# A change to a kernel

A Trainium2 kernel in raw Bass. Each change is traced through the code before it is run; then its result is given, and at the end why.

## The inputs

From the reference program:

~~~python
D_MODEL = 1024
BATCH = 1
SEQ = 512
DEPTH = 1
CHUNK = 64
N_META = 16
DN_HEADS = 8
DN_DK = 128
DN_DV = 256
DN_CONV = 4
DN_QK = DN_HEADS * DN_DK
DN_V = DN_HEADS * DN_DV
SB_HEADS = 8
SB_DH = 128
SB_W = SB_HEADS * SB_DH
SB_BLOCK = 128
D_FF = -(-8 * D_MODEL // (3 * 256)) * 256
PROJ_WIDTH = 2 * DN_QK + 2 * DN_V + 2 * DN_HEADS + 3 * SB_W + 2 * D_MODEL
RMS_EPS = 1e-6
L2_EPS = 1e-6
DEPTH_2 = 2
N_MIXERS = 3
GRID_W = 64
EPS = 1e-6
N_HEADS = 16
HEAD_DIM = D_MODEL // N_HEADS
N_KV_HEADS = 4
Q_BLOCK = 128
ROPE_THETA = 10000.0
HY_ORDER = 2
HY_EMB_DIM = 33
HY_FILTER_WIDTH = 64
HY_FAST_DECAY = 0.3
HY_SLOW_DECAY = 1.5
HY_TARGET = 1e-2
S5_GROUP = 16
S5_GROUPS = D_MODEL // S5_GROUP
S5_STATE = 64
S5_DT_MIN = 1e-3
S5_DT_MAX = 1e-1
D_FF_2 = 2816
_drawn_inputs = setup_inputs
def setup_inputs(seed=0):
    out = dict(first_inputs(seed))
    for name, value in second_inputs(seed + 1).items():
        if name != "x":
            out[name + "_2"] = value
    return out
def setup_inputs(seed=0):
    import zlib
    import numpy as np
    out = dict(_drawn_inputs(seed))
    spreads = {}
    factors = {'norm_mix_gain': 3.544,
     'dn_out_norm_gain': 7.885,
     'sb_q_norm_gain': 8.0,
     'sb_k_norm_gain': 8.0,
     'norm_ffn_gain': 3.778,
     'norm1_g_2': 5.568,
     'norm2_g_2': 8.0,
     'final_g_2': 2.96,
     'attn_q_gain_2': 8.0,
     'attn_k_gain_2': 8.0,
     'hy_conv_b_2': 5.709,
     'hy_f_b1_2': 4.761,
     'hy_f_b2_2': 3.686,
     'hy_f_freq_2': 8.0,
     'ffn_conv_b_2': 8.0}
    for name, (base, spread) in spreads.items():
        noise = np.random.default_rng([zlib.crc32(name.encode()), seed]).standard_normal(out[name].shape)
        drawn = base * np.exp(spread * noise) if base else spread * noise
        out[name] = __import__('jax').numpy.asarray(drawn.astype(out[name].dtype))
    for name, factor in factors.items():
        out[name] = (out[name] * factor).astype(out[name].dtype)
    return out
~~~

## The kernel

This version passes the check below. Parts that the changes do not touch are left out, as marked.

~~~python
from contextlib import ExitStack
import numpy as np
import concourse.bass as bass
from concourse import mybir
F32 = mybir.dt.float32
F32R = mybir.dt.float32r
ALU = mybir.AluOpType
ACT = mybir.ActivationFunctionType
AX = mybir.AxisListType
ds = bass.ds
P = 128
D = 1024
KD = D // P
SEQ = 512
# ... lines 15 to 17 left out
NT = SEQ // P
# ... lines 19 to 52 left out
def tables():
# ... lines 54 to 84 left out
    by_parity = np.concatenate([t[0::2], t[1::2]])
# ... lines 86 to 98 left out
def build(nc, A, out, stop=None):
    ctx = ExitStack()
    with ctx:
# ... lines 102 to 128 left out
        ident, triu, tril, pair_ones, vis_neg, dup0, dup1, rot = (square[:, n * P:(n + 1) * P] for n in range(8))
# ... lines 130 to 140 left out
        def cols(name, n, count):
# ... lines 142 to 182 left out
        S = fresh("S", HEADS, DV)
# ... lines 184 to 190 left out
        for g in range(2):
            group.append(dict(
# ... lines 193 to 200 left out
                sm=fresh(f"sm{g}", 8, G4)))
# ... lines 202 to 250 left out
        U = fresh("U", 3 * KD, SEQ)
        ZL = at("ZL", [KD, SEQ], work, dtype=F32R)
        ZH = at("ZH", [KD, SEQ], work + KD * SEQ, dtype=F32R)
        UP_AT = here[0]
        UP = fresh("UP", 2, SEQ + 2)
        PM = fresh("PM", 2, NT, SEQ)
        XZ = fresh("XZ", 4, SEQ)
        AS = fresh("AS", SEQ)
        YT = at("YT", [2, SEQ], UP_AT)
# ... lines 260 to 271 left out
        YF = fresh("YF", 2, 4, SEQ)
        ZK = fresh("ZK", NT, SEQ)
# ... lines 274 to 276 left out
        KP = fresh("KP", 2, 4, SEQ)
        YB = fresh("YB", 4, SEQ)
        assert here[0] <= hn_at - KD * T
        OUT = at("OUT", [NT, D], work)
        ps = ctx.enter_context(nc.psum_tensor("ps", [P, 8, 512], F32))
# ... lines 282 to 321 left out
        y_conv, y_f, y_ab, y_pm, y_n, y_rn = sem("y_conv"), sem("y_f"), sem("y_ab"), sem("y_pm"), sem("y_n"), sem("y_rn")
        y_t, y_tc, y_k, y_kc, y_kp = sem("y_t"), sem("y_tc"), sem("y_k"), sem("y_kc"), sem("y_kp")
        y_dft, y_zc, y_x, y_cb, y_y, y_inv, y_z = sem("y_dft"), sem("y_zc"), sem("y_x"), sem("y_cb"), sem("y_y"), sem("y_inv"), sem("y_z")
# ... lines 325 to 327 left out
        class Gemm:
# ... lines 329 to 361 left out
            def buf(self, t):
                return (self.f0 + t) % 2
# ... lines 364 to 403 left out
        def pe_tile(pe, gm, i, r, m, x, wide_t=False, ready=None):
            t = 2 * r + m
            b = gm.buf(t)
# ... lines 407 to 443 left out
        hy_out = Gemm(w_cols(A["hy_w_out_2"][0], 0), 4, KD)
# ... lines 445 to 447 left out
        def taken(eng, gm, i, t):
            eng.wait_ge(acc_free[gm.buf(t)], i * (gm.turn // 2) + gm.freed(t))
        def acc_in(eng, gm, i, t):
            eng.wait_ge(acc_ready, i * (2 * R) + gm.ready(t))
            return gm.buf(t)
# ... lines 453 to 492 left out
        def norm_add(dve, u, k):
# ... lines 494 to 496 left out
            dve.tensor_tensor(x, x, ps[:, 1 + k % 2 * 2, :], ALU.add).then_inc(n_add, 1)
        def norm_dve(dve, u, x, gain, n, shift=None):
            hi_all, lo_all, y_all = normed(n)
            def lo(k):
                dve.wait_ge(n_hi, KD * u + k + 1)
                y = y_all[:, k, :]
                if shift:
                    ins = dve.scalar_tensor_tensor(lo_all[:, k, :], y, shift(k), hi_all[:, k, :], ALU.add, ALU.subtract)
                else:
                    ins = dve.tensor_tensor(lo_all[:, k, :], y, hi_all[:, k, :], ALU.subtract)
# ... lines 507 to 532 left out
        def pe_gemm_pair(pe, gm, x, ready=None, after=None):
# ... lines 534 to 537 left out
            for i, slabs in turns:
                for u, r, m in gm.units(len(slabs)):
                    t, q = u // 2, u % 2
                    b = gm.buf(t)
# ... lines 542 to 556 left out
        def pool_split(pool, gm):
            for i, slabs in turns_of(gm):
                seen = set()
                for u, r, m in gm.units(len(slabs)):
                    if r not in seen:
                        pool.wait_ge(slot_full[gm.slot(r)], i * (16 * gm.parts * R // 2) + gm.full(r))
                        seen.add(r)
                    w, hi, lo = gm.view(r)[:, :, m * P:(m + 1) * P], gm.half(u, 0), gm.half(u, 1)
                    first, second = slice(0, gm.mid), slice(gm.mid, gm.kt)
# ... lines 566 to 569 left out
                    pool.tensor_tensor(lo[:, first, :], w[:, first, :], hi[:, first, :], ALU.subtract).then_inc(split_first, 1)
# ... lines 571 to 573 left out
                    pool.tensor_tensor(lo[:, second, :], w[:, second, :], hi[:, second, :], ALU.subtract).then_inc(split_ready, 1)
        def split_tile(eng, x, hi, lo):
            eng.tensor_copy(hi, x)
            eng.drain()
            return eng.tensor_tensor(lo, x, hi, ALU.subtract)
# ... lines 579 to 581 left out
                return ps[:, b, 0:n]
            c -= SEQ
            return ps[:, b + 1 + c // 416, c % 416:c % 416 + n]
        def sb_cols(x, t):
            return x[:, SB_AT[t]:SB_AT[t] + SEQ - SB_Q[t]]
# ... lines 587 to 593 stand in the diff
        one = lambda ap: ap.rearrange("(j k) -> j k", j=1)
        POOL_SMALL, ACT_SMALL = 16, 16
        def load_rows(eng, done, name, src, twice=False):
            r, n = ROWS[name]
            w = src.shape[-1]
            eng.dma_start(prow[r % P:r % P + n, r // P, 0:w], src).then_inc(done, 16)
            if twice:
                eng.dma_start(prow[r % P:r % P + n, r // P, w:2 * w], src).then_inc(done, 16)
# ... lines 602 to 622 left out
        def ada_dve(dve, i, c):
# ... lines 624 to 626 left out
            for h in range(2):
# ... lines 628 to 631 left out
                else:
# ... lines 633 to 635 left out
                    ins = dve.scalar_tensor_tensor(ads[:, j % 2, :] if k == KD - 1 else acc, w, scale, acc, ALU.mult, ALU.add)
# ... lines 637 to 646 left out
        def _(sp):
# ... lines 648 to 650 left out
            done = []
            for gm in plan:
# ... lines 653 to 669 left out
                if gm is hy_out:
# ... lines 671 to 674 left out
                    sp.wait_ge(y_dft, 2 * UNITS)
                done += [gm.last(r) for r in range(gm.nslab)]
                turns, rest = gm.nslab // R, gm.nslab % R
                for r in range(min(R, gm.nslab)):
                    if gm.s0 + r >= 2:
                        sp.wait_ge(split_ready, done[gm.s0 + r - 2])
                    if gm is hy_out and r == 1:
                        sp.wait_ge(y_inv, UNITS * NT)
# ... lines 683 to 698 left out
        def _(pool):
# ... lines 700 to 725 left out
            pool.tensor_tensor(wabl[:, :, :], wab[:, :, :], wabh[:, :, :], ALU.subtract).then_inc(wab_split, 1)
# ... lines 727 to 767 left out
            def filter_in(u):
                half_d = slice(u % 2 * SEQ, (u % 2 + 1) * SEQ)
# ... lines 770 to 772 left out
            def k_parts(u, f):
                pool.wait_ge(y_kc, 2 * u + f + 1)
                if u:
                    pool.wait_ge(y_cb, 4 * (u - 1) + 2 * f + 2)
                ce, co, se, so = (KS[:, n, :] for n in range(4))
                pool.tensor_tensor(KP[:, f, 0, :], ce, co, ALU.add)
# ... lines 779 to 794 stand in the diff
            filter_in(1)
            k_parts(0, 0)
            k_parts(0, 1)
            y_parts(0, 0)
            pool.wait_ge(y_pm, 2 * NT)
            filter_in(2)
            for u in range(UNITS):
                if u:
# ... lines 803 to 811 stand in the diff
            for gm in (hy_out, fc_in[1], fc_out[1]):
                pool_split(pool, gm)
        @block.tensor
        def _(pe):
# ... lines 816 to 823 left out
            for k in range(KD):
                if k >= 2:
                    pe.wait_ge(t_done, 2 * (k - 1))
                for n in range(NT):
                    mm = pe.transpose(ps[:, k % 2, n * P:(n + 1) * P], xt[:, n, k * P:(k + 1) * P], ident)
                mm.then_inc(t_ready, 1)
                pe.transpose(ps[:, 2 + k % 2, 0:META], mt[:, k * P:(k + 1) * P], ident[0:META, 0:META])\
# ... lines 831 to 834 left out
            for n in range(PT):
                mm = pe.transpose(ps[:, 4 + n // 4, n % 4 * P:(n % 4 + 1) * P], prow[:, n, :], ident)
# ... lines 837 to 851 left out
            for n in range(NT + 1):
                m, c0 = (P, META + n * P) if n < NT else (META, 0)
                pe.transpose(ps[0:m, 6, n * 16:(n + 1) * 16], abT[:, c0:c0 + m], ident[0:16, 0:16])
            pe.matmul(ps[:, 7, 0:16], ones[0:1, :], abrow[:, :], start=True, stop=True).then_inc(ab_ready, 1)
            def v_turn(i, t):
# ... lines 857 to 860 left out
                for c in range(NT):
                    mm = pe.transpose(ps[:, 6, c * P:(c + 1) * P], src[:, META + c * P:META + (c + 1) * P], ident)
                mm.then_inc(vt_ready, 1)
                pe.transpose(ps[0:META, 7, 0:P], src[:, 0:META], ident).then_inc(vt_ready, 1)
# ... lines 865 to 889 left out
            for h in range(HEADS):
                mm = pe.transpose(ps[0:m, 3 + h // 4, h % 4 * P:(h % 4 + 1) * P], KC[:, h, 0:m], ident)
            mm.then_inc(m_pe, 1)
            for l in range(4):
                pe.wait_ge(m_dve, 4 + 3 * l)
                for h in range(HEADS):
                    mm = pe.matmul(ps[0:m, 0, h * m:(h + 1) * m], mlm[:, h, :], my[:, h, :] if l else ident[0:m, 0:m],
# ... lines 897 to 915 left out
            with pe.Fori(0, NT) as c:
# ... lines 917 to 933 left out
                for l in range(LEVELS):
                    for g in range(2):
# ... lines 936 to 941 left out
                        for h in range(G4):
                            mm = pe.matmul(ps[:, b, h * P:(h + 1) * P], G["lm"][:, l % 2, h, :],
                                           G["y"][:, h, :] if l else ident, start=True, stop=True)
                        mm.then_inc(E["prod"], 1)
                        if l == 0:
                            for h in range(G4):
                                mm = pe.transpose(ps[:, b + 1, h * P:(h + 1) * P], G["k"][:, h, :], ident)
# ... lines 949 to 1018 left out
            def sv_turn(t):
# ... lines 1020 to 1023 left out
                pe.transpose(ps[:, 7, 0:P], NSQ[:, t % 2, T - P:T], ident).then_inc(sv_t, 1)
# ... lines 1025 to 1109 left out
            def q_part(n, bank, ks):
                gm, t, _ = GQ_TILES[n]
                if ks[0] == 0:
                    pe.wait_ge(split_first, gm.u0 + t + 1)
                    if n < AHEAD:
                        pe.wait_ge(acc_free[gm.buf(t)], gm.free(t))
                    else:
                        pe.wait_ge(a_done, n)
                for k in ks:
# ... lines 1119 to 1123 left out
                if ks[-1] == KD - 1:
                    mm.then_inc(acc_ready, 1)
            def v_turn_over(t):
                taken(pe, gq_v, 0, t)
                for c in range(NT):
                    mm = pe.transpose(ps[:, 4 + t, c * P:(c + 1) * P], PTB[:, 0, 0, t, c * P:(c + 1) * P], ident)
                mm.then_inc(sv_t, 1)
            def scores(e):
# ... lines 1132 to 1136 left out
                for s in range(2):
                    x = slice(s * HD, (s + 1) * HD)
                    mm = pe.matmul(ps[:, e % 2 * 2 + s, :], QG[x, p, q * P:(q + 1) * P], KDUP[x, p // 2, :], start=True, stop=True)
                mm.then_inc(a_s, 1)
            def turn_over(e):
                for s in range(2):
# ... lines 1143 to 1146 left out
                    for kt in range(NT):
                        mm = pe.transpose(ps[:, 4 + s, kt * P:(kt + 1) * P], PB[:, e % 2, s, kt * P:(kt + 1) * P], ident)
                    mm.then_inc(a_t, 1)
            def weighted(p):
# ... lines 1151 to 1153 left out
                for kt in range(NT):
                    for s in range(2):
                        x = slice(s * HD, (s + 1) * HD)
# ... lines 1157 to 1169 left out
            q_part(2, 2 * gq_q.buf(0), range(KD))
            k_dup(1)
            k_dup(2)
            q_part(3, 2 * gq_q.buf(1), range(4))
            qk_sum(2)
            k_dup(3)
            q_part(3, 2 * gq_q.buf(1), range(4, KD))
# ... lines 1177 to 1210 left out
            even_odd = lambda x, n: x.rearrange("p (h i e) -> p e h i", e=2, h=2)[:, n // 2, n % 2, :]
            def filter_tile(u, t, b):
                if t == 0:
                    pe.wait_ge(y_am, 1)
                    pe.wait_ge(y_w, 48 * (u + 1))
                for s in range(2):
                    mm = pe.matmul(ps[:, b + s, :], even_odd(A1[:, 1 - s, :], t), W3[:, :], start=True, stop=True)
                mm.then_inc(y_f, 1)
# ... lines 1219 to 1223 left out
            for i, slabs in turns_of(hy_in):
                for r in slabs:
                    for m in range(2):
# ... lines 1227 to 1231 left out
                        if n + 1 in FILTER_AT:
# ... lines 1233 to 1235 left out
                            filter_tile(0, t, 4 + t % 2 * 2)
                        if n == FILTER_FROM + 2 * NT:
                            filter_norm(0, 6)
            def turn_in(u):
                if u < 2:
                    pe.wait_ge(y_conv, (u + 1) * NT)
                else:
                    pe.wait_ge(y_z, (u - 1) * NT)
# ... lines 1244 to 1253 stand in the diff
                    pe.wait_ge(y_kc, 2 * u + 1)
                else:
                    pe.wait_ge(y_pm, (u + 1) * NT)
                    if u >= 2:
                        pe.wait_ge(y_rn, u + 1)
                        pe.wait_ge(y_z, (u - 1) * NT)
                fs = slice(f * P, (f + 1) * P)
# ... lines 1261 to 1265 left out
            def z_transform(u, f, norm=None):
                if f:
                    pe.wait_ge(y_x, 2 * u + 1)
                else:
                    pe.wait_ge(y_tc, (u + 1) * NT)
                    if u in (1, 2):
                        pe.wait_ge(y_pm, (u + 2) * NT)
                fs = slice(f * P, (f + 1) * P)
                for s in range(2):
                    for t in range(NT):
                        mm = pe.matmul(ps[:, 4 + s * 2 + t // 2, :], t_fwd[:, s, t, fs], ZK[:, t, :],
                                       start=t % 2 == 0, stop=t % 2 == 1)
                    if s == 0 and norm:
                        filter_norm(norm, 2)
                mm.then_inc(y_dft, 1)
            def filters(u):
# ... lines 1282 to 1292 stand in the diff
                                   start=f + s == 0, stop=f + s == 2)
                return mm
            def inverse(u):
                pe.wait_ge(y_y, 2 * u + 2)
                if u + 2 < UNITS:
                    pe.wait_ge(y_pm, (u + 2) * NT + 1)
                else:
                    pe.wait_ge(y_kc, 2 * UNITS)
                for c in range(NT):
                    if c >= 2 and u + 2 < UNITS:
                        pe.wait_ge(y_z, u * NT + c - 1)
                    for e in range(2):
                        for f in range(2):
                            mm = y_products(ps[:, c % 2 if u + 2 < UNITS else c, e * SEQ // 2:(e + 1) * SEQ // 2], c, e, f)
                    mm.then_inc(y_inv, 1)
            pe.wait_ge(y_pm, NT)
            turn_in(0)
            pe.wait_ge(table_full, 32)
            pe.wait_ge(y_rn, 1)
            taken(pe, hy_in, 2, 2 * R - 1)
            taken(pe, hy_in, 2, 2 * R - 2)
            k_transform(0, 0)
            z_transform(0, 0)
            k_transform(0, 1)
            pe.wait_ge(y_kc, 2)
            filter_tile(1, 0, 0)
            filter_tile(1, 1, 2)
            z_transform(0, 1)
            pe.wait_ge(y_pm, NT + 1)
            filter_tile(1, 2, 0)
            pe.wait_ge(y_pm, NT + 2)
            filter_tile(1, 3, 2)
            for u in range(UNITS - 1):
                if u:
                    z_transform(u, 0, u + 1)
                k_transform(u + 1, 0)
                if u:
                    z_transform(u, 1)
                k_transform(u + 1, 1)
# ... lines 1332 to 1337 stand in the diff
                else:
                    z_transform(u + 1, 0)
# ... lines 1340 to 1354 stand in the diff
            norm_pe(pe, 6)
            for n in range(NT):
                for h in range(2):
                    pe.wait_ge(n_out, 6 * KD + (KD if n else 4 * (h + 1)))
                    if n >= 1:
                        pe.wait_ge(f_out, 2 * n + h - 1)
                    for k in range(4):
                        mm = pe.transpose(ps[:, 4 + h, k * P:(k + 1) * P], HS[:, 4 * h + k, n * P:(n + 1) * P], ident)
                    mm.then_inc(f_t, 1)
        @block.scalar
        def _(act):
# ... lines 1366 to 1378 left out
            for part in range(2):
                for name, src in (("gq", A["attn_q_gain_2"]), ("gk", A["attn_k_gain_2"])):
                    r = ROWS[name][0]
                    act.dma_start(prow[r % P:r % P + 1, r // P, part * HD:(part + 1) * HD], src).then_inc(act_small_in, 16)
# ... lines 1383 to 1391 left out
            def conv_in(gm, i, t):
                b = acc_in(act, gm, i, t)
                act.activation(split(xpad[:, t % 2, 3:3 + T]), half(2 * b), ACT.Copy).then_inc(acc_free[b], 1)
# ... lines 1395 to 1401 left out
            act.activation(split(abT[:, :]), half(4, 16), ACT.Copy).then_inc(ab_l, 1)
# ... lines 1403 to 1428 left out
            with act.Fori(0, NT) as c:
# ... lines 1430 to 1437 left out
                for g in range(2):
                    G, E, b = group[g], chunk[g], 4 * g
                    act.activation(G["dt"][:, :, :], G["dt"][:, :, :], ACT.Exp, bias=zero, scale=1.0)
                    act.activation(G["sm"][:, 2:4, :], G["sm"][:, 0:2, :], ACT.Exp, bias=zero, scale=1.0).then_inc(E["expd"], 1)
                for l in range(1, LEVELS):
                    for g in range(2):
                        G, E, b = group[g], chunk[g], 4 * g
                        act.wait_ge(E["prod"], c * LEVELS + l + 1)
                        act.activation(G["lp"][:, 1, :, :], ps[:, b, :].rearrange("p (h n) -> p h n", h=G4), ACT.Copy)\
                            .then_inc(E["pcopy"], 1)
                for g in range(2):
                    G, E, b = group[g], chunk[g], 4 * g
                    act.wait_ge(E["wt"], c + 1)
                    act.activation(G["x"][:, :, :], ps[:, b, :].rearrange("p (h n) -> p h n", h=G4), ACT.Copy, scale=-1.0)\
                        .then_inc(E["nw"], 1)
                for g in range(2):
                    G, E, b = group[g], chunk[g], 4 * g
                    act.wait_ge(E["vn"], c + 1)
                    act.activation(G["lp"][:, :, :, :].rearrange("p a h n -> p a (h n)"), ps[:, b + 2:b + 4, :], ACT.Copy)\
                        .then_inc(E["vnc"], 1)
                for g in range(2):
                    G, E, b = group[g], chunk[g], 4 * g
                    act.wait_ge(E["o"], c + 1)
                    act.activation(VO[:, ds(c, 1), g * G4:(g + 1) * G4, :].rearrange("p c h n -> p (c h n)"),
                                   ps[:, b:b + 2, :].rearrange("p a n -> p (a n)"), ACT.Copy).then_inc(E["oc"], 1)
# ... lines 1463 to 1491 left out
            for i, slabs in groups(act, sb_qk):
                for t in range(2 * R):
# ... lines 1494 to 1497 left out
                    act.activation(split(QSK[:, ds(n, 1), :].rearrange("p a n -> p (a n)")), half(2 * b), ACT.Copy)\
# ... lines 1499 to 1502 left out
            def sb_evac(n):
# ... lines 1504 to 1507 left out
                act.activation(z[:, 0:SEQ], ps[:, 0, :], ACT.Copy, scale=s)
                act.activation(z[:, SEQ:SBW].rearrange("p (a n) -> p a n", a=2), ps[:, 1:3, 0:416], ACT.Copy, scale=s)\
# ... lines 1510 to 1515 left out
            def sb_weights(n):
                for h, x in enumerate((sbz[:, n % 3, 0:SEQ], sbz[:, n % 3, SEQ:SBW])):
                    act.wait_ge(sb_lw, 2 * n + h + 1)
                    act.activation(x, x, ACT.Exp, bias=zero, scale=1.0).then_inc(sb_w, 1)
            def sb_out(n):
                act.wait_ge(sb_o, n + 1)
                act.activation(QSK[:, n, 0:SEQ], ps[:, 6 + n % 2, :], ACT.Copy).then_inc(sb_oc, 1)
            for t in range(KD):
# ... lines 1524 to 1526 left out
                act.activation(split(NSQ[:, t % 2, :]), half(2 * b), ACT.Copy).then_inc(acc_free[b], 1)
# ... lines 1528 to 1538 left out
            act.activation(csil[:, :], cols("c", 0, KD), ACT.Silu).then_inc(silu_c, 1)
# ... lines 1540 to 1547 left out
            def hi_of(gm, n, i, r):
                taken(act, gm, i, 2 * r + 1)
                act.activation(AFH[:, i * R + r, :], ps[:, 1 + r % 2 * 2, :], ACT.Copy).then_inc(f_hi, 1)
# ... lines 1551 to 1560 left out
            def q_in(n):
# ... lines 1562 to 1566 left out
                act.activation(QG[:, place, :], x, ACT.Copy).then_inc(acc_free[b], 1)
# ... lines 1568 to 1573 left out
            def k_both(g):
                act.wait_ge(a_dup, g + 1)
                act.activation(KDUP[:, g, :], ps[:, 4 + g % 2, :], ACT.Copy).then_inc(a_dupc, 1)
            def v_in(t):
                b = acc_in(act, gq_v, 0, t)
                act.activation(PTB[:, 0, 0, t, :], ps[:, 2 * b, :], ACT.Copy).then_inc(acc_free[b], 1)
# ... lines 1580 to 1586 left out
            def turned(e):
# ... lines 1588 to 1590 left out
                for s in range(2):
                    act.wait_ge(a_t, 2 * e + s + 1)
                    act.activation(PTB[:, p % 2, s, :, q * P:(q + 1) * P], ps[:, 4 + s, :].rearrange("p (k n) -> p k n", k=NT), ACT.Copy)\
                        .then_inc(a_tc, 1)
            def heads_hi(p):
                act.wait_ge(a_o, p + 1)
                act.activation(OGH[:, p, :], ps[:, 6, :], ACT.Copy).then_inc(a_oc, 1)
# ... lines 1598 to 1625 left out
            def act_conv_ffn(l, u):
                norm_act(act, u, lambda k: H[:, k, META:T], SEQ, shift_of(l, 1), tile=residual((gq_out, hy_out)[l]))
# ... lines 1628 to 1646 left out
            for i, slabs in turns_of(hy_in):
                for t in range(2 * R):
# ... lines 1649 to 1652 left out
                    act.activation(UP[:, t % 2, 1:SEQ + 1], ps[:, 2 * b, :], ACT.Copy).then_inc(acc_free[b], 1)
                    if n == FILTER_FROM - 3:
                        sin_of(1)
                    if n - 1 in FILTER_AT:
                        filter_abs(0, FILTER_AT[n - 1])
# ... lines 1658 to 1664 stand in the diff
                    act.wait_ge(y_kp, 2 * u + f)
                act.activation(KS[:, :, :], ps[:, 0:4, :], ACT.Copy).then_inc(y_kc, 1)
            def z_even(u, f):
                act.wait_ge(y_dft, 2 * u + f + 1)
                if u or f:
                    act.wait_ge(y_cb, 4 * u + 2 * f)
                act.activation(XZ[:, 0:2, :], ps[:, 4:8:2, :], ACT.Copy).then_inc(y_zc, 1)
            def skipped(u, c):
# ... lines 1673 to 1677 left out
                act.activation(ytmp[:, c % 2, :], U[:, n, :], ACT.Copy, scale=col("skip", u // 2 * KD + n)).then_inc(y_sk, 1)
            def z_hi(u, c):
                n = u % 2 * NT + c
                act.wait_ge(y_z, u * NT + c + 1)
                act.activation(ZH[:, n, :], U[:, n, :], ACT.Copy).then_inc(y_hi, 1)
# ... lines 1683 to 1690 left out
            for u in range(UNITS):
                if 0 < u < UNITS - 1:
                    z_even(u, 0)
                if u + 1 < UNITS:
# ... lines 1695 to 1699 left out
                if u + 1 < UNITS:
                    k_out(u + 1, 1)
                    turned_in(u + 1)
                if u + 2 == UNITS:
# ... lines 1704 to 1706 left out
                if u + 2 < UNITS:
# ... lines 1708 to 1727 left out
        def _(dve):
# ... lines 1729 to 1745 left out
            def conv(gm, i, t, taps):
# ... lines 1747 to 1749 left out
                for j in range(1, 4):
                    dve.drain()
                    ins = dve.scalar_tensor_tensor(y, x[:, j:j + T], taps(j), y, ALU.mult, ALU.add)
# ... lines 1753 to 1762 left out
            dve.tensor_tensor(soft[:, 0, :, 0:8], soft[:, 0, :, 0:8], heads_of(ab[:, 8:16], NT + 1), ALU.add)
# ... lines 1764 to 1767 left out
            dve.scalar_tensor_tensor(soft[:, 0, :, 0:8], soft[:, 0, :, 0:8], 0.0, soft[:, 1, :, 0:8], ALU.max, ALU.add)
# ... lines 1769 to 1798 left out
            dve.tensor_tensor(ml[:, :, :], wide(msm[:, 0, :], m), h16(0), ALU.subtract)
            dve.tensor_tensor(msm[:, 1, :], h16(0)[:, :, m - 1], msm[:, 0, :], ALU.subtract).then_inc(m_dve, 1)
            dve.drain()
            dve.tensor_tensor(ml[:, :, :], ml[:, :, :], heads_of(masks[0:m, 1, 0:m], HEADS), ALU.add).then_inc(m_dve, 1)
# ... lines 1803 to 1807 left out
            for l in range(4):
# ... lines 1809 to 1811 left out
                if l == 0:
                    idn = heads_of(ident[0:m, 0:m], HEADS)
                    dve.tensor_tensor(mx[:, :, :], idn, mlm[:, :, :], ALU.subtract).then_inc(m_dve, 1)
                    dve.tensor_tensor(my[:, :, :], idn, h16(0), ALU.subtract).then_inc(m_dve, 1)
                else:
                    dve.tensor_copy(mp[:, :, :], h16(0)).then_inc(m_dve, 1)
                    dve.wait_ge(m_pe, 2 * l + 2)
                    dve.tensor_tensor(my[:, :, :], my[:, :, :], h16(1), ALU.subtract)
                    dve.tensor_tensor(mx[:, :, :], mx[:, :, :], h16(2), ALU.subtract).then_inc(m_dve, 1)
# ... lines 1821 to 1832 left out
            def stage_decay(c, g):
                G, E, hs = group[g], chunk[g], slice(g * G4, (g + 1) * G4)
                dve.tensor_copy(G["sm"][:, 6, :], b_tok[:, ds(c, 1), hs].rearrange("p c h -> p (c h)"))
                dve.tensor_copy(G["sm"][:, 7, :], g_tok[:, ds(c, 1), hs].rearrange("p c h -> p (c h)"))
                dve.drain()
                dve.tensor_copy(G["gb"][:, :, :], wide(G["sm"][:, 7, :])).then_inc(E["staged"], 1)
            def stage_k(c, g):
                hs = slice(g * G4, (g + 1) * G4)
                dve.tensor_copy(group[g]["k"][:, :, :], KC[:, hs, ds(c * P + META, P)]).then_inc(chunk[g]["staged"], 1)
            def chunk_dve(c, more):
                for g in range(2):
                    G, E, b = group[g], chunk[g], 4 * g
                    dve.wait_ge(E["gates"], c * 2 + 1)
                    dve.tensor_copy(G["sm"][:, 0, :], ps[:, b + 1, 0:G4])
                    dve.drain()
                    dve.tensor_tensor(G["dt"][:, :, :], heads4(b), wide(G["sm"][:, 0, :]), ALU.subtract)
                    dve.tensor_tensor(G["sm"][:, 1, :], heads4(b)[:, :, P - 1], G["sm"][:, 0, :], ALU.subtract)
# ... lines 1850 to 1866 left out
                    dve.tensor_tensor(G["sm"][:, 4, :], G["sm"][:, 6, :], G["sm"][:, 2, :], ALU.mult)
                    dve.scalar_tensor_tensor(G["q"][:, :, :], QC[:, hs, ds(c * P + META, P)], q_scale, G["x"][:, :, :], ALU.mult, ALU.mult)
                    dve.tensor_copy(G["sm"][:, 5, :], G["x"][:, :, P - 1])
                dve.drain()
                idn = heads_of(ident, G4)
                for g in range(2):
# ... lines 1873 to 1876 left out
                    dve.tensor_tensor(G["y"][:, :, :], idn, heads4(b), ALU.subtract).then_inc(E["inv"], 1)
                for g in range(2):
# ... lines 1879 to 1881 left out
                    dve.tensor_tensor(G["k"][:, :, :], heads4(b + 1), wide(G["sm"][:, 3, :]), ALU.mult).then_inc(E["kbg"], 1)
                for l in range(1, LEVELS):
                    for g in range(2):
                        G, E, b = group[g], chunk[g], 4 * g
                        dve.wait_ge(E["delta"], c * (2 * LEVELS - 3) + (2 * l - 1))
                        dve.tensor_tensor(G["y"][:, :, :], G["y"][:, :, :], heads4(b + 2), ALU.subtract).then_inc(E["inv"], 1)
                    for g in range(2 if l < LEVELS - 1 else 0):
                        G, E, b = group[g], chunk[g], 4 * g
                        dve.wait_ge(E["delta"], c * (2 * LEVELS - 3) + 2 * l)
                        dve.tensor_tensor(G["x"][:, :, :], G["x"][:, :, :], heads4(b + 3), ALU.subtract).then_inc(E["inv"], 1)
                for g in range(2):
# ... lines 1893 to 1895 left out
                    dve.tensor_tensor(vb, vsrc, wide(G["sm"][:, 6, :], DV), ALU.mult).then_inc(E["vb"], 1)
# ... lines 1897 to 1907 left out
                        ins = dve.scalar_tensor_tensor(Sh, Sh, G["sm"][:, 5, h:h + 1],
                                                       ps[:, b + 2 + h // 2, h % 2 * DV:(h % 2 + 1) * DV], ALU.mult, ALU.add)
# ... lines 1910 to 1946 left out
            def sb_soft(n):
# ... lines 1948 to 1950 left out
                dve.scalar_tensor_tensor(sbn[:, :], sbz[:, n % 3, :], 0.0, sbe[:, :], ALU.max, ALU.add).then_inc(sb_n, 1)
            def sb_log_w(n):
                z = sbz[:, n % 3, :]
                dve.wait_ge(sb_c, 2 * n + 1)
                dve.tensor_tensor(z[:, 0:SEQ], z[:, 0:SEQ], ps[:, 3, :], ALU.subtract).then_inc(sb_lw, 1)
                rest = z[:, SEQ:SBW].rearrange("p (a n) -> p a n", a=2)
                dve.wait_ge(sb_c, 2 * n + 2)
                dve.tensor_tensor(rest, rest, ps[:, 4:6, 0:416], ALU.subtract).then_inc(sb_lw, 1)
# ... lines 1959 to 1997 left out
            def add_residual(gm, u, gate=None, before=None):
                for t in range(KD):
# ... lines 2000 to 2005 left out
                    if gate is None:
                        dve.tensor_tensor(x, x, ps[:, 2 * b, :], ALU.add).then_inc(acc_free[b], 1)
                    else:
                        dve.scalar_tensor_tensor(x, ps[:, 2 * b, :], gate(t), x, ALU.mult, ALU.add).then_inc(acc_free[b], 1)
# ... lines 2010 to 2013 left out
            def gate_up(gm, n, i, r):
# ... lines 2015 to 2018 left out
                dve.tensor_tensor(AFL[:, j, :], prod, AFH[:, j, :], ALU.subtract).then_inc(f_split, 1)
# ... lines 2020 to 2027 left out
            dve.tensor_tensor(mod[:, :, :].rearrange("p l n -> p (l n)"), ps[:, 4, 0:ADA], cols("ada_b", 0, ADA), ALU.add)
            dve.drain()
            for l in range(2):
                for n, name in enumerate(("norm1", "norm2")):
                    c = (n * 3 + 1) * KD
                    ins = dve.scalar_tensor_tensor(gsc[:, l, n, :], mod[:, l, c:c + KD], 1.0, cols(name, l * KD, KD), ALU.add, ALU.mult)
# ... lines 2034 to 2043 left out
            def rope(n):
# ... lines 2045 to 2049 left out
                dve.tensor_tensor(x, x, rtmp[:, :], ALU.add).then_inc(a_done, 1)
# ... lines 2051 to 2065 left out
            def heads_lo(p):
                dve.wait_ge(a_oc, p + 1)
                dve.tensor_tensor(OGL[:, p, :], ps[:, 6, :], OGH[:, p, :], ALU.subtract).then_inc(split_x, 1)
# ... lines 2069 to 2093 left out
            def dve_conv_ffn(l, u):
                shift_dve(dve, u, l, 1)
                for i, slabs in turns_of(fc_in[l]):
                    for r in slabs:
# ... lines 2098 to 2100 left out
                        dve.tensor_scalar(y, x, dcol(f"fc_w{l}", j + KF), dcol(f"fc_b{l}", j), ALU.mult, ALU.add)
                        dve.drain()
                        dve.scalar_tensor_tensor(y[:, 1:SEQ], x[:, 0:SEQ - 1], dcol(f"fc_w{l}", j), y[:, 1:SEQ], ALU.mult, ALU.add)
                        dve.drain()
                        dve.scalar_tensor_tensor(y[:, 0:SEQ - 1], x[:, 1:SEQ], dcol(f"fc_w{l}", j + 2 * KF), y[:, 0:SEQ - 1],
                                                 ALU.mult, ALU.add).then_inc(acc_free[b], 1)
# ... lines 2107 to 2119 left out
            def sin_arg(n):
# ... lines 2121 to 2123 left out
                dve.tensor_scalar(x, ps[0:m, 7 - n, :], col(("b1", "b2")[n])[0:m], col("freq")[0:m], ALU.add, ALU.mult)
                dve.drain()
                dve.tensor_scalar(k, x, 1.0 / (2.0 * np.pi), rounder, ALU.mult, ALU.add)
                dve.drain()
                dve.tensor_scalar(k, k, rounder, None, ALU.subtract)
                dve.drain()
                dve.scalar_tensor_tensor(x, k, -two_pi_hi, x, ALU.mult, ALU.add)
                dve.drain()
                dve.scalar_tensor_tensor(x, k, -two_pi_lo, x, ALU.mult, ALU.add)
# ... lines 2133 to 2135 left out
            def hyena_conv(i, t):
                n = i * (2 * R) + t
                taken(dve, hy_in, i, t)
                x, y = UP[:, t % 2, :], U[:, n, :]
                dve.tensor_scalar(y, x[:, 0:SEQ], dcol("hy_w", n), dcol("hy_b", n), ALU.mult, ALU.add)
                dve.drain()
                dve.scalar_tensor_tensor(y, x[:, 1:SEQ + 1], dcol("hy_w", n + 3 * KD), y, ALU.mult, ALU.add)
                dve.drain()
                dve.scalar_tensor_tensor(y, x[:, 2:SEQ + 2], dcol("hy_w", n + 6 * KD), y, ALU.mult, ALU.add).then_inc(y_conv, 1)
# ... lines 2145 to 2158 left out
            def filter_sum(u, t):
# ... lines 2160 to 2165 left out
                else:
                    dve.tensor_tensor(x, x, y, ALU.max)
                    dve.drain()
                    dve.tensor_tensor(AS[:, :], AS[:, :], x, ALU.add).then_inc(y_n, 1)
                dve.drain()
            def norm_out(u, b):
                dve.wait_ge(y_f, u * (NT + 1) + NT + 1)
                dve.reciprocal(rn[:, u % 2, :], ps[:, b, 0:NT]).then_inc(y_rn, 1)
            for i, slabs in turns_of(hy_in):
                for t in range(2 * R):
# ... lines 2176 to 2179 left out
                    if n == FILTER_FROM - 2:
                        second_copy()
                    if n in FILTER_AT:
                        filter_out(0, FILTER_AT[n], 4 + FILTER_AT[n] % 2 * 2)
                    if n - 1 in FILTER_AT:
# ... lines 2185 to 2213 stand in the diff
                dve.wait_ge(y_hi, (u - 2) * NT + c + 1)
                dve.tensor_tensor(ZL[:, n, :], U[:, n, :], ZH[:, n, :], ALU.subtract).then_inc(split_x, 1)
            def gated(u, parts):
                for c in range(NT):
                    n = u % 2 * NT + c
                    z, y = U[:, n, :], ytmp[:, c % 2, :]
                    dve.wait_ge(y_sk, u * NT + c + 1)
                    dve.wait_ge(y_inv, u * NT + c + 1)
                    for x, dst in parts(c, pairs(y)):
                        dve.scalar_tensor_tensor(dst, x, rn[:, u % 2, c:c + 1], dst, ALU.mult, ALU.add)
                    dve.drain()
                    dve.tensor_tensor(z, y, U[:, KD + u // 2 * KD + n, :], ALU.mult).then_inc(y_z, 1)
                    if u + 2 < UNITS:
                        filter_sum(u + 2, c)
                    elif c:
                        z_lo(u, c - 1)
# ... lines 2230 to 2236 stand in the diff
            filter_sum(1, 0)
            filter_sum(1, 1)
            filter_out(1, 2, 0)
            filter_out(1, 3, 2)
            multiply(0, 1)
# ... lines 2242 to 2254 stand in the diff
            multiply(2, 0)
# ... lines 2256 to 2262 stand in the diff
            dve.wait_ge(n_rs, 7)
            for k in range(KD):
                dve.scalar_tensor_tensor(HS[:, k, :], H[:, k, META:T], col("final", k), NRS[:, 0:SEQ], ALU.mult, ALU.mult)\
                    .then_inc(n_out, 1)
            for n in range(NT):
# ... lines 2268 to 2285 left out
~~~

## The check

Each version is built for the chip and then run in the instruction-level simulator with its race detector on. The run must end, and the outputs must be finite and agree with the reference within bounds. A version can fail by a data race, a semaphore race, a deadlock, NaN or inf, wrong values, a read of memory that it has not written, or a refusal by the build. The simulator fills memory that was never written with NaN and refuses most reads of bytes that still belong to an earlier tile. The race detector takes semaphore waits and drains, with what follows from them, as order. Queue order serves between TensorE's matmuls and transposes, except in the row-tile case below; on another engine it does not order a compute instruction's write after an earlier compute instruction's read, whatever the distance. It also counts as data races, when nothing orders them, two engines on one PSUM bank and 32-partition quadrant, reads included; two matmuls from different row tiles of one tiling mode into one bank and quadrant; and two Pool instructions in which different Q7 cores both read or both write the same 16 partitions, the cores being counted from each operand's start partition. A wait on an engine's compute instruction covers its earlier compute instructions. Most reads of SBUF or PSUM bytes last written under another tensor's name are refused, padding included.

## Change 1, to the kernel above

~~~diff
--- before.py
+++ after.py
@@ -587,7 +587,8 @@
         FILTER_FROM = 13
         FILTER_AT = {FILTER_FROM + 2 * t: t for t in range(NT)}
         UNITS = 2 * ORDERS
-        LAST_ODD = [2 * hy_out.buf(0), 2 * hy_out.buf(1), 1, 3]
+        LAST_EVEN = [2 * hy_out.buf(0), 2 * hy_out.buf(1), 1, 3]
+        HALVES = (slice(0, SEQ // 2), slice(SEQ // 2, SEQ))
         def y_step(c, l, x=0):
             return c * (2 * LEVELS - 2) + ((2 * l if l else 1) + x)
         tile = lambda ap: ap.rearrange("j (k p) -> (j k) p", p=P)
@@ -779,16 +780,16 @@
                 pool.tensor_tensor(KP[:, f, 1, :], se, so, ALU.add)
                 pool.tensor_tensor(KP[:, f, 2, :], ce, co, ALU.subtract)
                 pool.tensor_tensor(KP[:, f, 3, :], so, se, ALU.subtract).then_inc(y_kp, 1)
-            def y_parts(u, f):
+            def y_parts(u, f, x=slice(0, SEQ), done=0):
                 if u:
                     pool.wait_ge(y_inv, u * NT)
-                c, si, cm, sm = (YB[:, n, :] for n in range(4))
-                pool.wait_ge(y_cb, 4 * u + 2 * f + 1)
-                pool.tensor_tensor(YF[:, f, 0, :], c, cm, ALU.add)
-                pool.tensor_tensor(YF[:, f, 2, :], c, cm, ALU.subtract)
-                pool.wait_ge(y_cb, 4 * u + 2 * f + 2)
-                pool.tensor_tensor(YF[:, f, 1, :], si, sm, ALU.subtract)
-                pool.tensor_tensor(YF[:, f, 3, :], si, sm, ALU.add).then_inc(y_y, 1)
+                c, si, cm, sm = (YB[:, n, x] for n in range(4))
+                pool.wait_ge(y_cb, 4 * u + 2 * f + 1 + done)
+                pool.tensor_tensor(YF[:, f, 0, x], c, cm, ALU.add)
+                pool.tensor_tensor(YF[:, f, 2, x], c, cm, ALU.subtract)
+                pool.wait_ge(y_cb, 4 * u + 2 * f + 2 + done)
+                pool.tensor_tensor(YF[:, f, 1, x], si, sm, ALU.subtract)
+                pool.tensor_tensor(YF[:, f, 3, x], si, sm, ALU.add).then_inc(y_y, 1)
             filter_in(0)
             pool_split(pool, hy_in)
             pool.wait_ge(y_pm, NT)
@@ -803,9 +804,12 @@
                     y_parts(u, 0)
                 if u + 1 < UNITS:
                     k_parts(u + 1, 0)
-                y_parts(u, 1)
                 if u + 1 < UNITS:
+                    y_parts(u, 1)
                     k_parts(u + 1, 1)
+                else:
+                    for n, x in enumerate(HALVES):
+                        y_parts(u, 1, x, 2 * n)
                 if u + 3 < UNITS:
                     pool.wait_ge(y_pm, (u + 3) * NT)
                     filter_in(u + 3)
@@ -1244,10 +1248,8 @@
                 if u:
                     pe.wait_ge(y_x, 2 * u)
                 for t in range(NT):
-                    if t >= 2:
-                        pe.wait_ge(y_tc, u * NT + t - 1)
                     for c in range(NT):
-                        mm = pe.transpose(ps[:, 4 + t % 2, c * P:(c + 1) * P], even_odd(U[:, u % 2 * NT + c, :], t), ident)
+                        mm = pe.transpose(ps[:, 4 + t, c * P:(c + 1) * P], even_odd(U[:, u % 2 * NT + c, :], t), ident)
                     mm.then_inc(y_t, 1)
             def k_transform(u, f):
                 if f:
@@ -1282,11 +1284,9 @@
                 pe.wait_ge(y_kc, 2 * u)
                 filter_tile(u, 0, 0)
                 filter_tile(u, 1, 2)
-                if u == 2:
-                    pe.wait_ge(y_rn, 2)
-                filter_tile(u, 2, 6)
                 pe.wait_ge(y_tc, u * NT)
-                filter_tile(u, 3, 4)
+                filter_tile(u, 2, 4)
+                filter_tile(u, 3, 6)
             def y_products(dst, c, e, f):
                 for s in range(2):
                     mm = pe.matmul(dst, YF[:, f, e * 2 + s, c * P:(c + 1) * P], t_inv[:, s, f, e * SEQ // 2:(e + 1) * SEQ // 2],
@@ -1332,6 +1332,7 @@
                 if u == 0:
                     pe.wait_ge(y_x, 2)
                     filter_norm(1, 6)
+                    pe.wait_ge(y_rn, 2)
                 turn_in(u + 1)
                 if u + 2 < UNITS:
                     filters(u + 2)
@@ -1340,15 +1341,18 @@
                 inverse(u)
             u = UNITS - 1
             z_transform(u, 1)
-            pe.wait_ge(y_x, 2 * UNITS)
             pe.wait_ge(y_z, u * NT)
-            for f in range(2):
-                pe.wait_ge(y_y, 2 * u + f + 1)
+            pe.wait_ge(y_y, 2 * u + 1)
+            for e in range(2):
+                if e:
+                    pe.wait_ge(y_x, 2 * UNITS + 1)
                 for c in range(NT):
-                    for e in range(2):
-                        mm = y_products(ps[:, (4 + c, LAST_ODD[c])[e], 0:SEQ // 2], c, e, f)
-                    if f:
-                        mm.then_inc(y_inv, 1)
+                    y_products(ps[:, (LAST_EVEN[c], 4 + c)[e], 0:SEQ // 2], c, e, 0)
+            for c in range(NT):
+                pe.wait_ge(y_y, 2 * u + 2 + c // 2)
+                for e in range(2):
+                    mm = y_products(ps[:, (LAST_EVEN[c], 4 + c)[e], 0:SEQ // 2], c, e, 1)
+                mm.then_inc(y_inv, 1)
             pe.wait_ge(y_z, u * NT + 1)
             pe_gemm(pe, hy_out, lambda k: (ZH[:, k, :], ZL[:, k, :]), lambda k: (split_x, NT + 2 * KD + k + 1))
             pe_conv_ffn(1, 5)
@@ -1658,7 +1662,7 @@
             def turned_in(u):
                 for t in range(NT):
                     act.wait_ge(y_t, u * NT + t + 1)
-                    act.activation(ZK[:, t, :], ps[:, 4 + t % 2, :], ACT.Copy).then_inc(y_tc, 1)
+                    act.activation(ZK[:, t, :], ps[:, 4 + t, :], ACT.Copy).then_inc(y_tc, 1)
             def k_out(u, f):
                 act.wait_ge(y_k, 2 * u + f + 1)
                 if u or f:
@@ -2185,29 +2189,31 @@
                         filter_sum(0, FILTER_AT[n - 1])
                     if n == FILTER_FROM + 2 * NT:
                         norm_out(0, 6)
-            def multiply(u, f):
+            def multiply(u, f, cols=(slice(0, SEQ),)):
                 dve.wait_ge(y_zc, 2 * u + f + 1)
                 dve.drain()
-                dve.tensor_tensor(XZ[:, 2, :], XZ[:, 0, :], ps[:, 5, :], ALU.subtract)
-                dve.tensor_tensor(XZ[:, 3, :], ps[:, 7, :], XZ[:, 1, :], ALU.subtract)
-                dve.drain()
-                dve.tensor_tensor(XZ[:, 0, :], XZ[:, 0, :], ps[:, 5, :], ALU.add)
-                dve.tensor_tensor(XZ[:, 1, :], XZ[:, 1, :], ps[:, 7, :], ALU.add).then_inc(y_x, 1)
+                for x in cols:
+                    dve.tensor_tensor(XZ[:, 2, x], XZ[:, 0, x], ps[:, 5, x], ALU.subtract)
+                    dve.tensor_tensor(XZ[:, 3, x], ps[:, 7, x], XZ[:, 1, x], ALU.subtract)
+                    dve.drain()
+                    dve.tensor_tensor(XZ[:, 0, x], XZ[:, 0, x], ps[:, 5, x], ALU.add)
+                    dve.tensor_tensor(XZ[:, 1, x], XZ[:, 1, x], ps[:, 7, x], ALU.add).then_inc(y_x, 1)
                 dve.drain()
                 dve.wait_ge(y_kp, 2 * u + f + 1)
                 if u or f:
                     dve.wait_ge(y_y, 2 * u + f)
-                zc, zs, zcm, zsm = (XZ[:, n, :] for n in range(4))
-                kc, ks, kcm, ksm = (KP[:, f, n, :] for n in range(4))
-                for part, (a, b, am, bm), op in ((0, (kc, ks, kcm, ksm), ALU.subtract), (1, (ks, kc, ksm, kcm), ALU.add)):
-                    dve.tensor_tensor(YB[:, part, :], zc, a, ALU.mult)
-                    dve.tensor_tensor(YT[:, 0, :], zs, b, ALU.mult)
-                    dve.tensor_tensor(YB[:, 2 + part, :], zcm, am, ALU.mult)
-                    dve.tensor_tensor(YT[:, 1, :], zsm, bm, ALU.mult)
-                    dve.drain()
-                    dve.tensor_tensor(YB[:, part, :], YB[:, part, :], YT[:, 0, :], op)
-                    dve.tensor_tensor(YB[:, 2 + part, :], YB[:, 2 + part, :], YT[:, 1, :], op).then_inc(y_cb, 1)
-                    dve.drain()
+                for x in cols:
+                    zc, zs, zcm, zsm = (XZ[:, n, x] for n in range(4))
+                    kc, ks, kcm, ksm = (KP[:, f, n, x] for n in range(4))
+                    for part, (a, b, am, bm), op in ((0, (kc, ks, kcm, ksm), ALU.subtract), (1, (ks, kc, ksm, kcm), ALU.add)):
+                        dve.tensor_tensor(YB[:, part, x], zc, a, ALU.mult)
+                        dve.tensor_tensor(YT[:, 0, x], zs, b, ALU.mult)
+                        dve.tensor_tensor(YB[:, 2 + part, x], zcm, am, ALU.mult)
+                        dve.tensor_tensor(YT[:, 1, x], zsm, bm, ALU.mult)
+                        dve.drain()
+                        dve.tensor_tensor(YB[:, part, x], YB[:, part, x], YT[:, 0, x], op)
+                        dve.tensor_tensor(YB[:, 2 + part, x], YB[:, 2 + part, x], YT[:, 1, x], op).then_inc(y_cb, 1)
+                        dve.drain()
             pairs = lambda x: x.rearrange("p (t e) -> p t e", e=2)
             def z_lo(u, c):
                 n = u % 2 * NT + c
@@ -2230,7 +2236,7 @@
                 if u + 2 >= UNITS:
                     z_lo(u, NT - 1)
             whole = lambda b, y: [(split(ps[:, b, :]).rearrange("p e t -> p t e"), y)]
-            by_parity = lambda c, y: [(ps[:, (4 + c, LAST_ODD[c])[e], 0:SEQ // 2], y[:, :, e]) for e in range(2)]
+            by_parity = lambda c, y: [(ps[:, (LAST_EVEN[c], 4 + c)[e], 0:SEQ // 2], y[:, :, e]) for e in range(2)]
             multiply(0, 0)
             filter_out(1, 0, 0)
             filter_out(1, 1, 2)
@@ -2242,13 +2248,13 @@
             filter_sum(1, 2)
             filter_sum(1, 3)
             norm_out(1, 6)
-            for t, b in enumerate((0, 2, 6, 4)):
+            for t, b in enumerate((0, 2, 4, 6)):
                 filter_out(2, t, b)
             gated(0, lambda c, y: whole(c % 2, y))
             norm_out(2, 2)
             multiply(1, 0)
             multiply(1, 1)
-            for t, b in enumerate((0, 2, 6, 4)):
+            for t, b in enumerate((0, 2, 4, 6)):
                 filter_out(3, t, b)
             gated(1, lambda c, y: whole(c % 2, y))
             norm_out(3, 2)
@@ -2256,7 +2262,7 @@
             multiply(2, 1)
             multiply(3, 0)
             gated(2, whole)
-            multiply(3, 1)
+            multiply(3, 1, HALVES)
             gated(3, by_parity)
             add_residual(hy_out, 5, lambda t: mod[:, 1, 2 * KD + t:2 * KD + t + 1])
             dve_conv_ffn(1, 5)
~~~

### Trace

1. The diff, in its order.
- Constants: `LAST_ODD` becomes `LAST_EVEN`, same banks; `HALVES` is columns 0:256 and 256:512.
- Pool: `y_parts` gains a column range and an offset `done` on `y_cb`. For u = 3, f = 1 it runs twice.
- PE `turn_in`: bank `4 + t` instead of `4 + t % 2`; the inner `y_tc` wait is removed.
- PE `filters`: tile 2 goes to banks 4,5 and tile 3 to 6,7, both after `y_tc`; the `y_rn` 2 wait moves ahead of `turn_in(1)`.
- PE last unit: the e and f order changes, as do the `y_x` and `y_y` waits.
- ACT `turned_in`: reads bank `4 + t`.
- DVE: `multiply` gains column halves; `by_parity` swaps banks; the `filter_out` bank tuples become (0, 2, 4, 6).

2. Last unit, counts. UNITS = 4.
- `multiply(3, 0)` brings `y_x` to 7 and `y_cb` to 14. `multiply(3, 1, HALVES)` brings `y_x` to 8 and 9, and `y_cb` to 15, 16, 17, 18.
- Pool half 0 waits for 12+2+1 = 15 and then 16. Half 1 with done=2 waits for 17 and 18.
- `y_y` goes 7 (f=0), 8, 9. PE waits for 2u+1 = 7, then 8 for c = 0,1 and 9 for c = 2,3. Its operand `YF[:, f, e * 2 + s, c * P:(c + 1) * P]` for c = 0,1 covers columns 0:256, which is half 0. The counts agree.

3. Last unit, SBUF. Do the halves collide on DVE? In the first loop, half 1's writes of `XZ[:, 2:4, 256:512]` touch no column of half 0. Within a half, a `dve.drain()` separates the reads of `XZ[:, 0, x]` from its overwrite. A drain stands before the products, and each part ends with one, so `YT` reuse is ordered. `YB` half 1 is disjoint from what Pool reads in half 0. Overwriting `YB` after f = 0 is covered by `dve.wait_ge(y_y, 7)`. `YF[:, 1]` was last read by `inverse(2)`, and Pool waits for `y_inv` 12.

4. Last unit, PSUM. The even parts go to banks {0, 2, 1, 3} in some order. `gated(2, whole)` read banks 0 to 3, and `pe.wait_ge(y_z, 12)` covers that. `inverse(2)` had already waited for `y_kc` 8, so `k_out(3, 1)` is done too. The odd parts go to banks 4 to 7, which hold `z_transform(3, 1)`. ACT reads 4 and 6 before `y_zc` 8, and DVE reads 5 and 7 before the second-half `y_x`. The wait `2 * UNITS + 1` = 9 is exactly that last increment. Each bank holds one accumulation group, with start at f+s = 0 and stop at f+s = 2, so no group clears another's bits. `by_parity` uses the same tuple as the writer. PE reaches `y_y` 7 without needing `y_x` 9, and DVE needs nothing PE withholds at that point, so no cycle appears.

5. `filters(u)`. Tiles 2 and 3 follow `pe.wait_ge(y_tc, u * NT)`, so all ACT reads of banks 4 to 7 from `turned_in(u - 1)` are complete. DVE's tuple (0, 2, 4, 6) matches the PE banks. Later `z_transform` calls wait for `y_pm` `(u + 2) * NT`. Consistent.

6. `turn_in(u)` for u ≥ 1. It now writes banks 4, 5, 6, 7, one per t, so the removed `y_tc` wait between t values protects nothing within a call. Across calls `pe.wait_ge(y_x, 2 * u)` covers `z_transform(u - 1, 1)`. For u = 1, `filter_norm(1, 6)` puts the norms in bank 6 and DVE's `norm_out(1, 6)` reads them; the added `pe.wait_ge(y_rn, 2)` stands before `turn_in(1)`. That reader is covered.

7. `turn_in(0)`. Who last read banks 6 and 7, and does PE know it? The previous code touched only banks 4 and 5 here; now t = 2 writes bank 6. The filter-0 sequence is `filter_tile(0, t, 4 + t % 2 * 2)`, then `filter_norm(0, 6)` at n = FILTER_FROM + 2*NT = 21. On DVE, also at n = 21, `norm_out(0, 6)` performs `dve.reciprocal(rn[:, u % 2, :], ps[:, b, 0:NT]).then_inc(y_rn, 1)` with b = 6.

8. PE's waits before that write, in order: `pe.wait_ge(y_pm, NT)`, then inside `turn_in(0)` `pe.wait_ge(y_conv, 4)`; `if u:` skips the `y_x` wait. Only after the call come `pe.wait_ge(table_full, 32)` and `pe.wait_ge(y_rn, 1)`. The wait naming the reciprocal is therefore too late for the new bank 6 write.

9. Could an earlier wait imply it? `y_pm` 4 belongs to the four outputs of filter 0, the last at n = 13 + 6 = 19, ahead of `norm_out`. `y_conv` 4 comes from the fourth of 24 convolutions. `filter_norm` itself precedes the reciprocal, so nothing it waited for can include it.

10. Could the gemm's buffer recycling imply it? hy_in has 24 tiles. PE's tile 23 reuses the accumulator of tile 21, freed by ACT's copy `UP[:, t % 2, 1:SEQ + 1]`. That copy needs the `UP` slot free, last read by the convolution of n = 19, so `y_conv` 20. DVE runs `norm_out(0, 6)` after the convolution of n = 21, two later. The exact wait lines of ACT are left out, but that double buffer calls for no more. The waits `taken(pe, hy_in, 2, 2 * R - 1)` also stand after `turn_in(0)`.

11. Consequence. PE transposes into bank 6, all 128 partitions and 512 columns, while DVE's read of `ps[:, 6, 0:4]` is unordered with it. The Trainium skill's PSUM page says a TensorE write and a VectorE access of one bank and quadrant must be separated by a semaphore, else a collision. If PE wins, the norms are also overwritten. Bank 7's last reader is filter tile 3, which the `y_pm` 4 wait addresses.

12. Weighing. The last-unit rewrite and the filter banks close with exact counts, and no deadlock, bounds or build fault shows. The open place is the first `turn_in`, where the bank 6 transpose is not ordered after `norm_out(0, 6)`. The detector judges by waits, so the forecast is a data race reported there.

Verdict before the run: it fails with a data race (chance of passing: 7 in 100).

### Result

The version failed with a data race.

~~~text
PsumBankConflict: PSUM bank conflict (core 0): PE WRITE(ps) and the earlier DVE READ(ps) both use PSUM bank 6, partitions 0-31, and nothing orders them: the earlier instruction is DVE instruction #1505 and engine PE is only synchronized with DVE instructions through #1501.
Prior Instruction I-19237 : DVE Reciprocal wait:S[y_f]>=5 out=[dt.float32@rn_159_set:[[8, 128], [1, 4]]] in=[dt.float32@ps_set+3072:[[4096, 128], [1, 4]]]  update:S[y_rn]++1
Current Instruction I-12161 :  PE Matmult out=[dt.float32@ps_set+3072:[[4096, 128], [1, 128]]] in=[dt.float32@square_59_set:[[1040, 128], [1, 128]], dt.float32@U_143_set+1:[[12288, 128], [2, 128]]] start_tensor_calc=True stop_tensor_calc=True is_transpose=True tile_size=(128, 128) tile_position=(0, 0) 
~~~

## Trying a fix

Steps 7 and 8 found it: the PE write is `turn_in(0)`'s t = 2 transpose into bank 6, and DVE #1505 is `norm_out(0, 6)`'s reciprocal, while PE knows DVE only through #1501. `pe.wait_ge(y_rn, 1)` must precede the call; `turn_in(1)` already has its wait.

~~~diff
--- before.py
+++ after.py
@@ -1307,7 +1307,7 @@
                     mm.then_inc(y_inv, 1)
             pe.wait_ge(y_pm, NT)
+            pe.wait_ge(y_rn, 1)
             turn_in(0)
             pe.wait_ge(table_full, 32)
-            pe.wait_ge(y_rn, 1)
             taken(pe, hy_in, 2, 2 * R - 1)
             taken(pe, hy_in, 2, 2 * R - 2)
~~~

The moved wait orders every transpose of `turn_in(0)` after the reciprocal. It cannot deadlock on printed lines: `filter_norm(0, 6)` is already queued on PE, and `norm_out(0, 6)` needs nothing from `turn_in(0)`. Later calls are covered by `y_x`, `y_tc` and `y_rn` 2. The remaining risk is a fault hidden so far in the halved last unit, whose counts 7, 8, 9 and 15 to 18 agree, or in left-out lines. Chance of passing: 88 in 100.

The patched version passed the check.

The run confirms that the moved `y_rn` wait clears the conflict and that no second fault shows; the patched version was not run on a chip. It cures the fault at the write and keeps the change whole. "must precede the call" is too strong: the wait need only precede the t = 2 transposes. As placed, it also holds t = 0 and 1, in banks 4 and 5, which the reported conflict does not call for.

## Why change 1 failed

The rule is the checker's: two engines on one PSUM bank and quadrant need an order between them, reads included. The PSUM page of the Trainium skill states the same for the hardware. Before the change the late wait was enough, because `turn_in(0)` stayed in banks 4 and 5.

On a chip nothing holds PE back either: an overlap raises `PSUM_COLLISION` with wrong reads, and an earlier PE write would corrupt the norms. Whether the timing would meet it is not run.

The trace in hindsight. The forecast was right. Steps 7 and 8 decided it, and both hold.

Step 10 rested on left-out lines: the ACT wait for the `UP` slot was inferred from the double buffer, giving `y_conv` 20. The message bears out its conclusion, since PE knew DVE only to a point before the reciprocal. Step 11's remark on bank 7 leans on left-out lines of `filter_out`. The patched version still writes bank 7 in `turn_in(0)`, but its moved `y_rn` wait also covers DVE's earlier reads, so that pass does not show that `y_pm` 4 alone is enough. The conclusions of steps 2 to 6 agree with that pass under this check.

To carry over. When a change spreads writes over more PSUM banks, find for each new bank the last access by every other engine before the write, also where it came before the first trip of the loop. Check that some wait ahead of the write orders it after that access; the wait may name the access itself or something that follows from it.
